# A change to a kernel

A Trainium2 kernel in Tile for eight cores. Each change is traced through the code before it is run; then its result is given, and at the end why.

## The inputs

From the reference program:

~~~python
D_MODEL = 1024
BATCH = 1
SEQ = 512
DEPTH = 1
CHUNK = 64
N_META = 16
N_PAD = CHUNK - N_META
EPS = 1e-6
SSD_EXPAND = 2
SSD_D_INNER = SSD_EXPAND * D_MODEL
SSD_HEAD_DIM = 64
SSD_N_HEADS = SSD_D_INNER // SSD_HEAD_DIM
SSD_N_GROUPS = 8
SSD_HEADS_PER_GROUP = SSD_N_HEADS // SSD_N_GROUPS
SSD_D_STATE = 128
SSD_CONV_W = 4
SSD_CONV_DIM = SSD_D_INNER + 2 * SSD_N_GROUPS * SSD_D_STATE
SC_WIDTH = D_MODEL
SC_CONV_W = 3
N_BRANCH = 2
PEER_HEADS = 8
PEER_N_KEYS = 128
PEER_N_EXPERTS = PEER_N_KEYS * PEER_N_KEYS
PEER_D_KEY = 256
PEER_HALF = PEER_D_KEY // 2
PEER_TOPK = 16
PEER_BLOCK = CHUNK
PROJ_SIZES = (
    SSD_D_INNER,
    SSD_D_INNER,
    SSD_N_GROUPS * SSD_D_STATE,
    SSD_N_GROUPS * SSD_D_STATE,
    SSD_N_HEADS,
    SC_WIDTH,
    SC_WIDTH,
    SC_WIDTH,
    N_BRANCH * D_MODEL,
)
PROJ_TOTAL = sum(PROJ_SIZES)
kernel_name = "hybrid_ssd_shortconv_peer_block"
~~~

The reference program's inputs, by name, type and shape, before any split over the cores:

~~~text
x: bfloat16 [1, 512, 1024]
meta_tokens: bfloat16 [16, 1024]
ln_mix: bfloat16 [1, 1024]
w_in: bfloat16 [1, 1024, 11296]
ssd_conv_w: bfloat16 [1, 4096, 4]
ssd_conv_b: bfloat16 [1, 4096]
ssd_dt_bias: bfloat16 [1, 32]
ssd_a_log: bfloat16 [1, 32]
ssd_d: bfloat16 [1, 32]
ssd_norm: bfloat16 [1, 2048]
ssd_w_out: bfloat16 [1, 2048, 1024]
sc_conv_w: bfloat16 [1, 1024, 3]
sc_w_out: bfloat16 [1, 1024, 1024]
w_o: bfloat16 [1, 1024, 1024]
ln_ffn: bfloat16 [1, 1024]
peer_w_q: bfloat16 [1, 1024, 2048]
peer_sub_keys: bfloat16 [1, 8, 2, 128, 128]
peer_u: bfloat16 [1, 16384, 1024]
peer_v: bfloat16 [1, 16384, 1024]
ln_final: bfloat16 [1024]
~~~

## The kernel

This version passes the check below. Parts that the changes do not touch are left out, as marked.

~~~python
import math
import concourse.bass as bass
from concourse import mybir
ACT = mybir.ActivationFunctionType
ALU = mybir.AluOpType
AX = mybir.AxisListType
BF = mybir.dt.bfloat16
F32 = mybir.dt.float32
I32 = mybir.dt.int32
GROUPS = [list(range(8))]
ALL = ("core_a", "core_b", "hbm")
def input_shard_spec():
    return {
        "peer_u": (None, ALL, None),
        "peer_v": (None, ALL, None),
        "ssd_norm": (None, ALL),
        "ssd_dt_bias": (None, ALL),
        "ssd_a_log": (None, ALL),
        "ssd_d": (None, ALL),
        "sc_conv_w": (None, ALL, None),
        "peer_w_q": (None, None, ALL),
        "peer_sub_keys": (None, ALL, None, None, None),
    }
def kernel(tc, ins, outs):
    nc = tc.nc
    out = outs[0]
    pid = nc.sync.partition_id()
    V, S, P, T = nc.vector, nc.scalar, nc.gpsimd, nc.tensor
    KB = 1024
    from contextlib import ExitStack
    with tc.sbuf_pool(name="big", bufs=1) as big, tc.sbuf_pool(name="cst", bufs=1) as cst, \
# ... lines 32 to 34 left out
        def bank(tag, dt=F32, n=512):
            return psp.tile([128, n], dt, name="b_" + tag, tag=tag, bufs=1 if tag in ("cv", "m") else 2)
        def at(name, shape, dt, off):
            return big.tile(shape, dt, name=name, offset=off)
# ... lines 39 to 58 left out
        for t in range(4):
            nc.sync.dma_start(out=xr[t][:], in_=x[0, t * 128:(t + 1) * 128, :])
        rows0 = cst.tile([8, 128], BF, name="rows0")
        nc.scalar.dma_start(out=rows0[:], in_=ins["ln_mix"][0, :].rearrange("(k p) -> k p", p=128))
        nc.scalar.dma_start(out=xm[:], in_=ins["meta_tokens"][:, :])
        rows = cst.tile([22, 128], BF, name="rows")
        hv = cst.tile([128, 3, 4], BF, name="hv")
        scw = cst.tile([128, 3], BF, name="scw")
        cwr = cst.tile([128, 4, 4], BF, name="cwr")
        def wload(dst, col):
            nc.sync.dma_start(out=dst, in_=w_in[0, :, col].rearrange("(k p) c -> p k c", p=128))
        wload(wA[:, :, 512:516], bass.ds(pid * 4 + 6144, 4))
        wload(wA[:, :, 0:256], bass.ds(pid * 256 + 2048, 256))
        nc.sync.dma_start(out=cwr[:, 0:2, :], in_=cw[0, bass.ds(pid * 256, 256), :].rearrange("(m p) k -> p m k", p=128))
        nc.sync.dma_start(out=rows[18:20, :], in_=cb[0, bass.ds(pid * 256, 256)].rearrange("(k p) -> k p", p=128))
        nc.sync.dma_start(out=rows[20:21, :], in_=cb[0, bass.ds(pid * 128 + 2048, 128)].rearrange("(k p) -> k p", p=128))
        nc.sync.dma_start(out=rows[21:22, :], in_=cb[0, bass.ds(pid * 128 + 3072, 128)].rearrange("(k p) -> k p", p=128))
        wload(wA[:, :, 256:384], bass.ds(pid * 128 + 4096, 128))
        nc.sync.dma_start(out=hv[:, 0, :], in_=ins["ssd_dt_bias"][0:1, :].to_broadcast([128, 4]))
        nc.sync.dma_start(out=hv[:, 1, :], in_=ins["ssd_a_log"][0:1, :].to_broadcast([128, 4]))
        nc.sync.dma_start(out=rows[0:8, :], in_=ins["ln_ffn"][0, :].rearrange("(k p) -> k p", p=128))
        nc.sync.dma_start(out=rows[8:16, :], in_=ins["ln_final"][:].rearrange("(k p) -> k p", p=128))
        nc.sync.dma_start(out=rows[16:18, :], in_=ins["ssd_norm"][0, :].rearrange("(k p) -> k p", p=128))
        wload(wA[:, :, 384:512], bass.ds(pid * 128 + 5120, 128))
        nc.sync.dma_start(out=cwr[:, 2, :], in_=cw[0, bass.ds(pid * 128 + 2048, 128), :])
        nc.sync.dma_start(out=cwr[:, 3, :], in_=cw[0, bass.ds(pid * 128 + 3072, 128), :])
        nc.sync.dma_start(out=hv[:, 2, :], in_=ins["ssd_d"][0:1, :].to_broadcast([128, 4]))
        nc.sync.dma_start(out=scw[:], in_=ins["sc_conv_w"][0, :, :])
        wload(wz[:], bass.ds(pid * 256, 256))
        wload(wsc[:, :, 128:256], bass.ds(pid * 128 + 7200, 128))
        wload(wsc[:, :, 256:384], bass.ds(pid * 128 + 8224, 128))
        wload(wsc[:, :, 0:128], bass.ds(pid * 128 + 6176, 128))
        wload(wg[:, :, 0:128], bass.ds(pid * 128 + 9248, 128))
        wload(wg[:, :, 128:256], bass.ds(pid * 128 + 10272, 128))
        x_own = at("x_own", [64, 1024], BF, 96 * KB)
        nc.sync.dma_start(out=x_own[:], in_=x[0, bass.ds(pid * 64, 64), :])
        for q in range(4):
            nc.sync.dma_start(out=w_out[:, q * 4:(q + 1) * 4, :],
                              in_=ins["ssd_w_out"][0, q * 512:(q + 1) * 512, :].rearrange("(k p) d -> p k d", p=128))
        for q in range(2):
            nc.sync.dma_start(out=w_sc[:, q * 4:(q + 1) * 4, :],
                              in_=ins["sc_w_out"][0, q * 512:(q + 1) * 512, :].rearrange("(k p) d -> p k d", p=128))
        ident = cst.tile([128, 128], BF, name="ident")
        P.memset(ident[:], 0.0)
        P.affine_select(out=ident[:], in_=ident[:], compare_op=ALU.not_equal, fill=1.0, base=0,
                        pattern=[[-1, 128]], channel_multiplier=1)
        mhalf = cst.tile([128, 4], F32, name="mhalf")
        P.memset(mhalf[:], -0.5)
        trif = cst.tile([128, 128], F32, name="trif")
        P.memset(trif[:], 1.0)
        P.affine_select(out=trif[:], in_=trif[:], compare_op=ALU.is_ge, fill=0.0, base=0,
                        pattern=[[1, 128]], channel_multiplier=-1)
        negm = cst.tile([128, 4, 128], BF, name="negm")
        P.memset(negm[:], 0.0)
        P.affine_select(out=negm[:], in_=negm[:], compare_op=ALU.is_ge, fill=-30000.0, base=0,
                        pattern=[[0, 4], [1, 128]], channel_multiplier=-1)
        onesb = cst.tile([128, 128], BF, name="onesb")
        P.memset(onesb[:], 1.0)
        onesf = cst.tile([128, 128], F32, name="onesf")
        P.memset(onesf[:], 1.0)
        iotaI = cst.tile([128, 128], I32, name="iotaI")
        P.iota(iotaI[:], pattern=[[1, 128]], base=0, channel_multiplier=0)
        pt = bank("f", BF, 1024)
        T.transpose(pt[:, 0:8], rows0[:], ident[0:8, 0:8])
        ln_mix = cst.tile([128, 8], F32, name="ln_mix")
        V.tensor_copy(out=ln_mix[:], in_=pt[:, 0:8])
        pm = bank("m")
        pdt = pm[:, 0:20]
        pmv = pm[:, 32:128].rearrange("p (j t) -> p j t", j=6)
        junk2 = at("junk2", [128, 1024], BF, E0)
        xin = xr + [xm]
        rsl = {}
        def stat(t):
            xt, np_ = xin[t], 16 if t == 4 else 128
            ss = p1.tile([128, 1], F32, name="ss", bufs=5)
            rs = rsl[t] = p1.tile([128, 1], F32, name="rs", bufs=5)
            if t in (1, 4):
                V.tensor_tensor_reduce(out=junk2[0:np_], in0=xt[0:np_], in1=xt[0:np_], scale=1.0 / 1024, scalar=1e-6,
                                       op0=ALU.mult, op1=ALU.add, accum_out=ss[0:np_])
            else:
                S.activation(out=junk[0:np_], in_=xt[0:np_], func=ACT.Square, scale=1.0 / 32, accum_out=ss[0:np_])
                P.tensor_scalar(ss[0:np_], ss[0:np_], 1e-6, None, ALU.add)
            return P.tensor_tensor(out=rs[0:np_], in0=ss[0:np_], in1=mhalf[0:np_, 0:1], op=ALU.pow)
        pts = {}
        def scale(t):
            xt, np_ = xin[t], 16 if t == 4 else 128
            V.tensor_scalar(xt[0:np_], xt[0:np_], rsl[t][0:np_], None, ALU.mult)
            nv = 5 if t < 4 else 8
            pa = bank("s", BF, 1024)
            pb = bank("f", BF, 1024) if t < 4 else None
            for k in range(8):
                T.transpose((pa if k < nv else pb)[:, k * np_:(k + 1) * np_], xt[0:np_, k * 128:(k + 1) * 128],
                            ident[0:np_, 0:np_])
            pts[t] = pa, pb
        def evac(t):
            np_, col = (16, 0) if t == 4 else (128, 16 + 128 * t)
            nv = 5 if t < 4 else 8
            pa, pb = pts[t]
            ev = V.tensor_tensor(out=xnT[:, 0:nv, col:col + np_],
                                 in0=pa[:, 0:nv * np_].rearrange("p (k t) -> p k t", k=nv),
                                 in1=ln_mix[:, 0:nv].unsqueeze(2).to_broadcast([128, nv, np_]), op=ALU.mult)
            for k in range(nv, 8):
                S.activation(out=xnT[:, k, col:col + np_], in_=pb[:, k * np_:(k + 1) * np_], func=ACT.Copy,
                             scale=ln_mix[:, k:k + 1])
            return ev
        with tc.manual_schedule(engines={mybir.EngineType.DVE, mybir.EngineType.Pool}):
            stat(0)
            stat(1)
# ... lines 167 to 179 left out
        def dtmm(c, np_, lo):
            for k in range(8):
                T.matmul(pdt[0:np_, c * 4:c * 4 + 4], xnT[:, k, lo:lo + np_], wA[:, k, 512:516],
                         start=(k == 0), stop=(k == 7))
        with tc.issue_after(ev3.ins):
            identf = cst.tile([128, 128], F32, name="identf")
            V.tensor_copy(out=identf[:], in_=ident[:])
            trib = cst.tile([128, 128], BF, name="trib")
            V.tensor_copy(out=trib[:], in_=trif[:])
            iotab = cst.tile([128, 128], BF, name="iotab")
            V.tensor_copy(out=iotab[:], in_=iotaI[:])
            sel = cst.tile([128, 16], BF, name="sel")
            with nc.allow_low_precision(reason="0/1 selection, exact"):
                V.tensor_reduce(out=sel[:], in_=ident[:].rearrange("p (r i) -> p i r", i=16), axis=AX.X, op=ALU.add)
        cwh = cst.tile([128, 16], F32, name="cwh")
        V.tensor_scalar(cwh[:], cwr[:].rearrange("p j k -> p (j k)"), 0.5, None, ALU.mult)
        pt = bank("f", BF, 1024)
        T.transpose(pt[:, 0:22], rows[:], ident[0:22, 0:22])
        vecs = cst.tile([128, 22], F32, name="vecs")
        V.tensor_copy(out=vecs[:], in_=pt[:, 0:22])
        ln_ffn = vecs[:, 0:8]
        normg = vecs[:, 16:18]
        cbh = cst.tile([128, 4], F32, name="cbh")
        V.tensor_scalar(cbh[:], vecs[:, 18:22], 0.5, None, ALU.mult)
        hvf = cst.tile([128, 3, 4], F32, name="hvf")
        V.tensor_copy(out=hvf[:], in_=hv[:])
# ... lines 206 to 208 left out
        dD = cst.tile([128, 4, 128], BF, name="dD")
        dcw = at("dcw", [128, 8, 128], BF, 106 * KB)
        with tc.issue_after(last_pow.ins):
            for k in range(8):
                P.tensor_scalar(dcw[:, k, :], ident[:], cwh[:, 8 + k:9 + k], None, ALU.mult)
            for h in range(4):
                P.tensor_scalar(dD[:, h, :], ident[:], hvf[:, 2, h:h + 1], None, ALU.mult)
        dtr = cst.tile([128, 5, 4], F32, name="dtr")
        V.memset(dtr[:], 0.0)
        V.tensor_tensor(out=dtr[:, 0:4, :], in0=pdt[:, 0:16].rearrange("p (c h) -> p c h", c=4),
                        in1=hvf[:, 0, :].unsqueeze(1).to_broadcast([128, 4, 4]), op=ALU.add)
        V.tensor_tensor(out=dtr[0:16, 4, :], in0=pdt[0:16, 16:20], in1=hvf[0:16, 0, :], op=ALU.add)
        dta = cst.tile([128, 5, 4], F32, name="dta")
        ea = cst.tile([128, 4], F32, name="ea")
        S.activation(out=ea[:], in_=hvf[:, 1, :], func=ACT.Exp)
        S.activation(out=dta[:], in_=dtr[:], func=ACT.Abs)
        S.activation(out=dta[:], in_=dta[:], func=ACT.Exp, scale=-1.0)
        S.activation(out=dta[:], in_=dta[:], func=ACT.Ln, bias=1.0)
        dt = cst.tile([128, 5, 4], F32, name="dt")
        V.scalar_tensor_tensor(out=dt[:], in0=dtr[:], scalar=0.0, in1=dta[:], op0=ALU.max, op1=ALU.add)
        adt = cst.tile([128, 5, 4], F32, name="adt")
        V.scalar_tensor_tensor(out=adt[:], in0=dt[:], scalar=-1.0, in1=ea[:].unsqueeze(1).to_broadcast([128, 5, 4]),
                               op0=ALU.mult, op1=ALU.mult)
        def proj(ps, w, n=1):
            w_ = 512 // n
            for t in range(n):
                for k in range(8):
                    mm = T.matmul(ps[:, t * w_:(t + 1) * w_], w[:, k, :], xnT[:, k, 16 + t * w_:16 + (t + 1) * w_],
                             start=(k == 0), stop=(k == 7))
            return mm
        def projm(j, w):
            for k in range(8):
                T.matmul(pmv[:, j, :], w[:, k, :], xnT[:, k, 0:16], start=(k == 0), stop=(k == 7))
        cv = []
        pres = []
        for j in range(4):
            w = wA[:, :, j * 128:(j + 1) * 128]
            ps = bank("pj")
            mm = proj(ps, w, 2 if j == 0 else 1)
            if j == 2:
                lastp = mm
            projm(j, w)
            pre = p1.tile([128, 531], BF, name="pre") if j < 2 else at(f"pre{j}", [128, 531], BF, (96 + 2 * j) * KB)
            P.memset(pre[:, 0:3], 0.0)
            S.activation(out=pre[:, 3:19], in_=pmv[:, j, :], func=ACT.Copy)
            S.activation(out=pre[:, 19:531], in_=ps[:], func=ACT.Copy)
            pres.append(pre)
        for j in range(4):
            pre = pres[j]
            c = p1.tile([128, 528], BF, name=f"cv{j}", bufs=1)
            t = at(f"ct{j}", [128, 528], F32, E0 + 2112 * (j % 2))
            if j < 2:
                S.activation(out=t[:], in_=pre[:, 3:531], func=ACT.Identity, scale=cwh[:, j * 4 + 3:j * 4 + 4],
                             bias=cbh[:, j:j + 1])
                for k in range(3):
                    V.scalar_tensor_tensor(out=t[:], in0=pre[:, k:k + 528], scalar=cwh[:, j * 4 + k:j * 4 + k + 1],
                                           in1=t[:], op0=ALU.mult, op1=ALU.add)
            else:
                pc = bank("cv" if j == 2 else "pj")
                pcm = pm[:, 128 + 16 * j:144 + 16 * j]
                for k in range(4):
# ... lines 270 to 278 left out
        with tc.high_priority():
            ahi = cst.tile([128, 16], BF, name="ahi")
            alo = cst.tile([128, 16], BF, name="alo")
            adt2 = adt[:].rearrange("p c h -> p (c h)")
            pac = bank("s")
            with tc.issue_after(lastp.ins):
                T.matmul(pac[:, 0:16], trif[:], adt2[:, 0:16], start=True, stop=True)
                T.matmul(pac[0:16, 16:20], trif[0:16, 0:16], adt2[0:16, 16:20], start=True, stop=True)
                T.matmul(pac[:, 20:36], onesf[:], adt2[:, 0:16], start=True, stop=True)
                T.matmul(pac[:, 36:40], onesf[0:16, :], adt2[0:16, 16:20], start=True, stop=True)
            V.tensor_copy(out=ahi[:], in_=adt2[:, 0:16])
            V.tensor_tensor(out=alo[:], in0=adt2[:, 0:16], in1=ahi[:], op=ALU.subtract)
            nacum = cst.tile([128, 20], F32, name="nacum")
            V.memset(nacum[:], 0.0)
            V.tensor_scalar(nacum[:, 0:16], pac[:, 0:16], -1.0, None, ALU.mult)
            V.tensor_scalar(nacum[0:16, 16:20], pac[0:16, 16:20], -1.0, None, ALU.mult)
            ldt = cst.tile([128, 16], F32, name="ldt")
            V.tensor_scalar(ldt[:], dt[:].rearrange("p c h -> p (c h)")[:, 0:16], 1e-30, None, ALU.max)
            S.activation(out=ldt[:], in_=ldt[:], func=ACT.Ln)
            bL = cst.tile([128, 16], F32, name="bL")
            V.tensor_tensor(out=bL[:], in0=ldt[:], in1=nacum[:, 0:16], op=ALU.add)
            wend = cst.tile([128, 20], F32, name="wend")
            V.memset(wend[:], 0.0)
            V.tensor_tensor(out=wend[:, 0:16], in0=pac[:, 20:36], in1=nacum[:, 0:16], op=ALU.add)
            V.tensor_tensor(out=wend[0:16, 16:20], in0=pac[0:16, 36:40], in1=nacum[0:16, 16:20], op=ALU.add)
            S.activation(out=wend[:], in_=wend[:], func=ACT.Exp)
            V.tensor_tensor(out=wend[:], in0=wend[:], in1=dt[:].rearrange("p c h -> p (c h)"), op=ALU.mult)
            etot = cst.tile([128, 20], F32, name="etot")
            S.activation(out=etot[:], in_=pac[:, 20:40], func=ACT.Exp)
            eac = cst.tile([128, 16], F32, name="eac")
            S.activation(out=eac[:], in_=nacum[:, 0:16], func=ACT.Exp, scale=-1.0)
        Lx = p1.tile([128, 4, 4, 128], BF, name="Lx", bufs=1)
        for c in range(4):
            pseg = bank("s")
            T.matmul(pseg[:], ident[:], negm[:].rearrange("p h l -> p (h l)"), start=True, stop=False)
            for h in range(4):
                i = c * 4 + h
                sl = pseg[:, h * 128:(h + 1) * 128]
                T.matmul(sl, ahi[:, i:i + 1].to_broadcast([128, 128]), trib[:], start=False, stop=False)
                T.matmul(sl, alo[:, i:i + 1].to_broadcast([128, 128]), trib[:], start=False, stop=(h == 3))
            for h in range(4):
                i = c * 4 + h
                S.activation(out=Lx[:, c, h, :], in_=pseg[:, h * 128:(h + 1) * 128], func=ACT.Exp,
                             bias=bL[:, i:i + 1])
        ysend = cst.tile([128, 8, 2, 64], BF, name="ysend")
        gsend = cst.tile([128, 8, 3, 64], BF, name="gsend")
        def chunk_T(c):
            n = 128 if c < 4 else 16
            pt = bank("pj", BF, 1024)
            for j in range(3):
                src = cv[j][:, 16 + 128 * c:144 + 128 * c] if c < 4 else cv[j][:, 0:16]
                T.transpose(pt[0:n, j * 128:(j + 1) * 128], src, ident[:])
            xsT = p1.tile([128, 384], BF, name="xsT", bufs=5)
            S.activation(out=xsT[0:n], in_=pt[0:n, 0:384], func=ACT.Copy)
            xw = p1.tile([128, 256], BF, name="xw", bufs=2)
            P.tensor_tensor(out=xw[0:n].rearrange("p (h q) -> p h q", h=4),
                            in0=xsT[0:n, 0:256].rearrange("p (h q) -> p h q", h=4),
                            in1=wend[0:n, c * 4:c * 4 + 4].unsqueeze(2).to_broadcast([n, 4, 64]), op=ALU.mult)
            ps = bank("s")
            T.matmul(ps[:, 0:256], xsT[0:n, 256:384], xw[0:n], start=True, stop=True)
            return xsT, ps
        pcb = bank("cv")
        for c in range(4):
            cs_ = slice(16 + 128 * c, 144 + 128 * c)
            T.matmul(pcb[:, 128 * c:128 * c + 128], cv[2][:, cs_], cv[3][:, cs_], start=True, stop=True)
        cbb = p1.tile([128, 512], BF, name="cbb", bufs=1)
        S.activation(out=cbb[:], in_=pcb[:], func=ACT.Copy)
        st = None
        stb, xsTs = [], []
        for c in (4, 0, 1, 2, 3):
            if c == 3:
                pt = bank("pj", BF, 1024)
                for j in range(2):
                    T.transpose(pt[:, j * 128:(j + 1) * 128], cv[j][:, 400:528], ident[:])
                xsT = p1.tile([128, 384], BF, name="xsT", bufs=5)
                S.activation(out=xsT[:, 0:256], in_=pt[:, 0:256], func=ACT.Copy)
            else:
                xsT, ps = chunk_T(c)
                st2 = p1.tile([128, 256], F32, name="st", bufs=2)
                if st is None:
                    V.tensor_copy(out=st2[:], in_=ps[:, 0:256])
                else:
                    V.tensor_tensor(out=st2[:].rearrange("p (h q) -> p h q", h=4),
                                    in0=st[:].rearrange("p (h q) -> p h q", h=4),
                                    in1=etot[:, c * 4:c * 4 + 4].unsqueeze(2).to_broadcast([128, 4, 64]), op=ALU.mult)
                    V.tensor_tensor(out=st2[:], in0=st2[:], in1=ps[:, 0:256], op=ALU.add)
                sb = p1.tile([128, 256], BF, name="stb", bufs=4)
                S.activation(out=sb[:], in_=st2[:], func=ACT.Copy)
                stb.append(sb)
                st = st2
            if c < 4:
                xsTs.append(xsT)
                V.tensor_tensor(out=Lx[:, c], in0=Lx[:, c],
                                in1=cbb[:, 128 * c:128 * c + 128].unsqueeze(1).to_broadcast([128, 4, 128]),
                                op=ALU.mult)
        zs = []
        for cc in range(2):
# ... lines 376 to 381 left out
            z_ = p1.tile([128, 512], BF, name="zs", bufs=2)
            zt_ = zt if cc == 0 else at("zt1", [128, 512], F32, E0 + 8352)
            S.activation(out=zt_[:], in_=pz[:], func=ACT.Tanh, scale=0.5)
            V.scalar_tensor_tensor(out=z_[:], in0=zt_[:], scalar=1.0, in1=pz[:], op0=ALU.add, op1=ALU.mult)
            zs.append(z_)
        for c in range(4):
            py = bank("pj")
            xsT = xsTs[c]
            for h in range(4):
                hs = slice(h * 64, h * 64 + 64)
                T.matmul(py[:, hs], Lx[:, c, h, :], xsT[:, hs], start=True, stop=False)
                T.matmul(py[:, hs], dD[:, h, :], xsT[:, hs], start=False, stop=True)
            T.matmul(py[:, 256:512], cv[3][:, 16 + 128 * c:144 + 128 * c], stb[c][:], start=True, stop=True)
            y = p1.tile([128, 256], F32, name="y")
            V.tensor_tensor(out=y[:].rearrange("p (h q) -> p h q", h=4),
                            in0=py[:, 256:512].rearrange("p (h q) -> p h q", h=4),
                            in1=eac[:, c * 4:c * 4 + 4].unsqueeze(2).to_broadcast([128, 4, 64]), op=ALU.mult)
            V.tensor_tensor(out=y[:], in0=y[:], in1=py[:, 0:256], op=ALU.add)
            P.tensor_tensor(out=y[:], in0=y[:], in1=zs[c // 2][:, (c % 2) * 256:(c % 2) * 256 + 256], op=ALU.mult)
            yj = p1.tile([128, 256], BF, name="yj", bufs=1)
            ss = p1.tile([128, 1], F32, name="yss")
            S.activation(out=yj[:], in_=y[:], func=ACT.Square, accum_out=ss[:])
            V.tensor_scalar(ss[:], ss[:], 1.0 / 256, 4e-6, ALU.mult, ALU.add)
            rs = p1.tile([128, 1], F32, name="yrs")
            P.tensor_tensor(out=rs[:], in0=ss[:], in1=mhalf[:, 0:1], op=ALU.pow)
            yn = p1.tile([128, 256], BF, name="yn")
            V.tensor_scalar(yn[:], y[:], rs[:], None, ALU.mult)
            pt = bank("cv", BF, 1024)
            for m in range(2):
                T.transpose(pt[:, m * 128:(m + 1) * 128], yn[:, m * 128:(m + 1) * 128], ident[:])
                last_y = S.activation(out=ysend[:, 2 * c:2 * c + 2, m, :],
                             in_=pt[:, m * 128:(m + 1) * 128].rearrange("p (s t) -> p s t", s=2),
                             func=ACT.Copy, scale=normg[:, m:m + 1])
        projm(4, wsc[:, :, 128:256])
        projm(5, wsc[:, :, 256:384])
        scwf = cst.tile([128, 3], F32, name="scwf")
        V.tensor_copy(out=scwf[:], in_=scw[:])
        pc1 = bank("f")
        proj(pc1, wsc[:, :, 128:256])
        S.activation(out=scs[:, 0:16], in_=pmv[:, 4, :], func=ACT.Copy)
        S.activation(out=scs[:, 16:528], in_=pc1[:], func=ACT.Copy)
        pc2 = bank("f")
        proj(pc2, wsc[:, :, 256:384])
        V.tensor_tensor(out=sp[:, 0:2], in0=scs[:, 14:16], in1=pmv[:, 5, 14:16], op=ALU.mult)
        V.tensor_tensor(out=sp[:, 2:514], in0=scs[:, 16:528], in1=pc2[:], op=ALU.mult)
        S.activation(out=sq[:], in_=sp[:, 0:512], func=ACT.Copy, scale=scwf[:, 0:1])
        for k in range(1, 3):
            V.scalar_tensor_tensor(out=sq[:], in0=sp[:, k:k + 512], scalar=scwf[:, k:k + 1], in1=sq[:],
# ... lines 430 to 432 left out
        V.tensor_tensor(out=gsend[:, :, 0, :], in0=sq[:].rearrange("p (s t) -> p s t", s=8),
                        in1=pc3[:].rearrange("p (s t) -> p s t", s=8), op=ALU.mult)
        for m in range(2):
            pg = bank("f")
            proj(pg, wg[:, :, m * 128:(m + 1) * 128])
            last_g = S.activation(out=gsend[:, :, 1 + m, :], in_=pg[:].rearrange("p (s t) -> p s t", s=8), func=ACT.Tanh,
                         scale=0.5)
        pt = bank("f", BF, 1024)
        for k in range(8):
            T.transpose(pt[:, k * 64:(k + 1) * 64], x_own[:, k * 128:(k + 1) * 128], ident[0:64, 0:64])
        xoT = cst.tile([128, 512], BF, name="xoT")
        V.tensor_copy(out=xoT[:], in_=pt[:, 0:512])
        ph1.close()
        ph2 = ExitStack()
        wk = ph2.enter_context(tc.sbuf_pool(name="p2", bufs=1, reuse_waits="tile"))
        def tt2():
            return wk.tile([128, 512], F32, name="t2k", tag="t2k", bufs=3)
        grecv = at("grecv", [128, 8, 3, 64], BF, E0 + 10400)
        with tc.collective(replica_groups=GROUPS, shared_outs=[grecv[:]], sems=1, stream="g") as cc:
            inc = cc.remote_dma_broadcast_einops(grecv[:], gsend[:], remote_sem=cc.sems[0],
                                                 rearrange="R p S m t -> S p R m t")
            cc.wait_inc(cc.sems[0], inc, acquire=[grecv[:]])
        yrecv = at("yrecv", [128, 8, 2, 64], BF, E0 + 8352)
        with tc.collective(replica_groups=GROUPS, shared_outs=[yrecv[:]], sems=1) as cc:
            inc = cc.remote_dma_broadcast_einops(yrecv[:], ysend[:], remote_sem=cc.sems[0],
                                                 rearrange="R p S m t -> S p R m t")
            cc.wait_inc(cc.sems[0], inc, acquire=[yrecv[:]])
        u, v = ins["peer_u"], ins["peer_v"]
        urs = [at(f"ur{i}", [128, 1024], BF, (128 + 2 * i) * KB) for i in range(16)]
        UTs = [at(f"UT{i}", [128, 8, 128], BF, (96 + 2 * i) * KB) for i in range(16)]
        def uload(i):
            return nc.sync.dma_start(out=urs[i][:], in_=u[0, i * 128:(i + 1) * 128, :])
        def utrans(i, on_v=False, tag="f"):
            pt = bank(tag, BF, 1024)
            for k in range(8):
                T.transpose(pt[:, k * 128:(k + 1) * 128], urs[i][:, k * 128:(k + 1) * 128], ident[:])
            dst = UTs[i][:].rearrange("p a b -> p (a b)")
            if on_v:
                V.tensor_copy(out=dst, in_=pt[:])
            else:
                S.activation(out=dst, in_=pt[:], func=ACT.Copy)
        def after(dma, mm):
            tc.add_manual_dep(dma.ins, mm.ins.name,
                              mybir.DependencyInfo(mybir.DependencyClass.Sync, mybir.DependencyReason.DATA),
                              reason="keep the DMA queues free for the exchange")
            return dma
        for q in range(4):
            nc.sync.dma_start(out=w_o[:, q * 2:(q + 1) * 2, :],
                              in_=ins["w_o"][0, q * 256:(q + 1) * 256, :].rearrange("(k p) d -> p k d", p=128))
        w_q = cst.tile([128, 8, 256], BF, name="w_q")
        nc.sync.dma_start(out=w_q[:], in_=ins["peer_w_q"][0].rearrange("(k p) c -> p k c", p=128))
        kraw = cst.tile([128, 2, 128], BF, name="kraw")
        nc.sync.dma_start(out=kraw[:], in_=ins["peer_sub_keys"][0, 0].rearrange("j k d -> k j d"))
        for i in range(16):
            dma = uload(i)
            if i > 1:
                after(after(dma, last_y), last_g)
        keysT = cst.tile([128, 2, 128], BF, name="keysT")
        pt = bank("f", BF, 1024)
        for j in range(2):
            T.transpose(pt[:, j * 128:(j + 1) * 128], kraw[:, j, :], ident[:])
        with tc.issue_after(last_y.ins):
            S.activation(out=keysT[:].rearrange("p a b -> p (a b)"), in_=pt[:, 0:256], func=ACT.Copy)
            for i in range(2):
                utrans(i)
        m1 = tt2()
        mg = wk.tile([128, 512], BF, name="mg")
        for hh in range(2):
            pss = bank("pj" if hh == 0 else "s")
            for j in range(4):
                jj = hh * 4 + j
                for k in range(16):
                    mm = T.matmul(pss[:, j * 64:(j + 1) * 64], w_out[:, k, jj * 128:(jj + 1) * 128],
                                  yrecv[:, k // 2, k % 2, :], start=(k == 0), stop=(k == 15))
            cs_ = slice(hh * 256, hh * 256 + 256)
            V.scalar_tensor_tensor(out=m1[:, cs_].rearrange("p (a b) -> p a b", a=4),
                                   in0=grecv[:, hh * 4:hh * 4 + 4, 1, :], scalar=1.0,
                                   in1=pss[:, 0:256].rearrange("p (a b) -> p a b", a=4), op0=ALU.add, op1=ALU.mult)
        psc = bank("pj")
        for j in range(8):
            for k in range(8):
                mm = T.matmul(psc[:, j * 64:(j + 1) * 64], w_sc[:, k, j * 128:(j + 1) * 128], grecv[:, k, 0, :],
                         start=(k == 0), stop=(k == 7))
        m2 = tt2()
        V.scalar_tensor_tensor(out=m2[:].rearrange("p (a b) -> p a b", a=8), in0=grecv[:, :, 2, :], scalar=1.0,
                               in1=psc[:].rearrange("p (a b) -> p a b", a=8), op0=ALU.add, op1=ALU.mult)
        V.tensor_tensor(out=mg[:, 0:256], in0=m1[:, 0:256], in1=m2[:, 0:256], op=ALU.add)
        V.tensor_tensor(out=mg[:, 256:512], in0=m1[:, 256:512], in1=m2[:, 256:512], op=ALU.add)
        with tc.issue_after(mm.ins):
            for i in range(2, 4):
                utrans(i)
        pws = [bank("cv"), bank("s")]
        for j in range(8):
            for k in range(8):
                mm = T.matmul(pws[j // 4][:, (j % 4) * 64:(j % 4 + 1) * 64], w_o[:, k, j * 128:(j + 1) * 128],
                              mg[:, k * 64:(k + 1) * 64], start=(k == 0), stop=(k == 7))
        with tc.issue_after(mm.ins):
            for i in range(4, 6):
                utrans(i)
        hT = wk.tile([128, 8, 64], F32, name="hT")
        hT2 = hT[:].rearrange("p a b -> p (a b)")
        hsq = wk.tile([128, 512], BF, name="hsq")
        for hh in range(2):
            cs_ = slice(hh * 256, hh * 256 + 256)
            V.scalar_tensor_tensor(out=hT2[:, cs_], in0=pws[hh][:, 0:256], scalar=0.5, in1=xoT[:, cs_], op0=ALU.mult,
                                   op1=ALU.add)
            V.tensor_tensor(out=hsq[:, cs_], in0=hT2[:, cs_], in1=hT2[:, cs_], op=ALU.mult)
        pn = bank("m")
        for k in range(8):
            mm = T.matmul(pn[0:64, 0:1], hsq[:, k * 64:(k + 1) * 64], onesb[:, 0:1], start=(k == 0), stop=(k == 7))
        ms = wk.tile([64, 1], F32, name="ms")
        msi = V.tensor_scalar(ms[:], pn[0:64, 0:1], 1.0 / 1024, 1e-6, ALU.mult, ALU.add)
        r2 = wk.tile([64, 1], F32, name="r2")
        P.tensor_tensor(out=r2[:], in0=ms[:], in1=mhalf[0:64, 0:1], op=ALU.pow)
        hg = tt2()
        with tc.issue_after(msi.ins):
            V.tensor_tensor(out=hg[:].rearrange("p (a b) -> p a b", a=8), in0=hT[:],
                            in1=ln_ffn.unsqueeze(2).to_broadcast([128, 8, 64]), op=ALU.mult)
        dg = wk.tile([64, 64], F32, name="dg")
        V.tensor_scalar(dg[:], identf[0:64, 0:64], r2[:], None, ALU.mult)
        with tc.issue_after(mm.ins):
            utrans(6)
        mm = T.matmul(pn[:, 64:128], onesf[0:64, :], dg[:], start=True, stop=True)
        x2T = wk.tile([128, 8, 64], BF, name="x2T")
        x2i = V.tensor_tensor(out=x2T[:], in0=hg[:].rearrange("p (a b) -> p a b", a=8),
                        in1=pn[:, 64:128].unsqueeze(1).to_broadcast([128, 8, 64]), op=ALU.mult)
        x2all = at("x2all", [128, 8, 8, 64], BF, 24 * KB)
        with tc.collective(replica_groups=GROUPS, shared_outs=[x2all[:]], sems=1) as cc:
            inc = cc.remote_dma_broadcast_einops(x2all[:], x2T[:], remote_sem=cc.sems[0],
                                                 repeat="R p k t -> S p R k t")
            cc.wait_inc(cc.sems[0], inc, acquire=[x2all[:]])
        with tc.issue_after(mm.ins):
            for i in range(7, 16):
                tag = "f" if i in (7, 8, 11, 12, 15) else "s"
                if i in (7, 9, 11, 14):
                    utrans(i, False, tag)
                else:
                    with tc.issue_after(x2i.ins):
                        utrans(i, True, tag)
        qT = at("qT", [128, 2, 4, 2, 64], BF, 20 * KB)
        sv = wk.tile([128, 4, 2, 16], F32, name="sv")
        sb_ = at("sbits", [128, 8, 128], I32, 0)
        for j in range(2):
            pq = bank("pj")
            for k in range(8):
                mm = T.matmul(pq[:], w_q[:, k, j * 128:(j + 1) * 128], x2all[:, :, k, :], start=(k == 0), stop=(k == 7))
                if (j, k) == (0, 0):
                    gate2 = mm
            S.activation(out=qT[:, j].rearrange("p r h t -> p h r t"),
                         in_=pq[:].rearrange("p (h r t) -> p h r t", h=2, r=4), func=ACT.Copy)
        for hh in range(2):
            pscore = bank("s")
            for pj in range(4):
                pr, j = hh * 2 + pj // 2, pj % 2
                T.matmul(pscore[:, pj * 128:(pj + 1) * 128], qT[:, j, pr].rearrange("p h t -> p (h t)"),
                         keysT[:, j, :], start=True, stop=True)
            V.scalar_tensor_tensor(out=sb_[:, hh * 4:hh * 4 + 4, :],
                                   in0=pscore[:].bitcast(I32).rearrange("p (a b) -> p a b", a=4), scalar=-128,
                                   in1=iotaI[:].unsqueeze(1).to_broadcast([128, 4, 128]),
                                   op0=ALU.bitwise_and, op1=ALU.bitwise_or)
            sbf = sb_[:].bitcast(F32)
            for pj in range(4):
                pr, j, i = hh * 2 + pj // 2, pj % 2, hh * 4 + pj
                V.max(out=sv[:, pr, j, 0:8], in_=sbf[:, i, :])
                sw_ = wk.tile([128, 128], F32, name="swork", bufs=2)
# ... lines 598 to 601 left out
        ix1 = wk.tile([128, 4, 16], I32, name="ix1", bufs=1)
        ix2 = wk.tile([128, 4, 16], I32, name="ix2", bufs=1)
        V.tensor_scalar(ix1[:], svi[:, :, 0, :], 127, 7, ALU.bitwise_and, ALU.logical_shift_left)
        V.tensor_scalar(ix2[:], svi[:, :, 1, :], 127, None, ALU.bitwise_and)
        s1c = wk.tile([128, 4, 16], F32, name="s1c", bufs=1)
        s2c = wk.tile([128, 4, 16], F32, name="s2c", bufs=1)
        V.scalar_tensor_tensor(out=s1c[:], in0=sv[:, :, 0, :], scalar=-0.0625,
                               in1=sv[:, :, 0, 0:1].to_broadcast([128, 4, 16]), op0=ALU.add, op1=ALU.subtract)
        V.tensor_tensor(out=s2c[:], in0=sv[:, :, 1, :], in1=sv[:, :, 1, 0:1].to_broadcast([128, 4, 16]),
                        op=ALU.subtract)
        cand = wk.tile([128, 4, 53], F32, name="cand", bufs=1)
        cidx = wk.tile([128, 4, 53], I32, name="cidx", bufs=1)
        off = 0
        for a0, na, nb in ((0, 1, 16), (1, 1, 8), (2, 3, 5), (5, 3, 2), (8, 8, 1)):
            def blk(t, lo=off, na=na, nb=nb):
                return t[:, :, lo:lo + na * nb].rearrange("p r (a b) -> p r a b", a=na)
            def A_(t, a0=a0, na=na, nb=nb):
                return t[:, :, a0:a0 + na].unsqueeze(3).to_broadcast([128, 4, na, nb])
            def B_(t, na=na, nb=nb):
                return t[:, :, 0:nb].unsqueeze(2).to_broadcast([128, 4, na, nb])
            V.tensor_tensor(out=blk(cand), in0=A_(s1c), in1=B_(s2c), op=ALU.add)
            V.tensor_tensor(out=blk(cidx), in0=A_(ix1), in1=B_(ix2), op=ALU.bitwise_or)
            off += na * nb
        comb = wk.tile([128, 4, 53], I32, name="comb", bufs=1)
        V.scalar_tensor_tensor(out=comb[:], in0=cand[:].bitcast(I32), scalar=-16384, in1=cidx[:],
                               op0=ALU.bitwise_and, op1=ALU.bitwise_or)
        cbf = comb[:].bitcast(F32)
        tv = wk.tile([128, 4, 16], F32, name="tv", bufs=1)
        cw2 = wk.tile([128, 4, 53], F32, name="cw2", bufs=1)
# ... lines 631 to 636 left out
        j1 = wk.tile([128, 64], I32, name="j1", bufs=1)
        j2 = wk.tile([128, 64], I32, name="j2", bufs=1)
# ... lines 639 to 641 left out
        ge = wk.tile([128, 4, 16], F32, name="ge")
        S.activation(out=ge[:].rearrange("p a b -> p (a b)"), in_=tv[:].rearrange("p a b -> p (a b)"), func=ACT.Exp)
        P3 = wk.tile([128, 3, 64], BF, name="P3")
        V.tensor_copy(out=P3[:, 0, :], in_=j1[:])
        V.tensor_copy(out=P3[:, 1, :], in_=j2[:])
        gs = wk.tile([128, 4], F32, name="gs")
        V.tensor_reduce(out=gs[:], in_=ge[:], axis=AX.X, op=ALU.add)
        V.reciprocal(out=gs[:], in_=gs[:])
        V.tensor_tensor(out=P3[:, 2, :].rearrange("p (a b) -> p a b", a=4), in0=ge[:],
                        in1=gs[:].unsqueeze(2).to_broadcast([128, 4, 16]), op=ALU.mult)
        pt = bank("s", BF, 1024)
        for i in range(3):
            for hp in range(2):
                hs = slice(hp * 64, hp * 64 + 64)
                T.transpose(pt[hs, i * 64:(i + 1) * 64], P3[hs, i, :], ident[hs, hs])
        jb = wk.tile([128, 192], BF, name="jb")
        V.tensor_copy(out=jb[:], in_=pt[:, 0:192])
        jr = wk.tile([128, 192], BF, name="jr")
        with tc.collective(replica_groups=GROUPS, shared_outs=[jr[:]], sems=1, stream="g") as cc:
            inc = cc.remote_dma_broadcast_einops(jr[:], jb[:], remote_sem=cc.sems[0], rearrange="R (S p) f -> S (R p) f")
            cc.wait_inc(cc.sems[0], inc, acquire=[jr[:]])
        jT = wk.tile([128, 3, 64], F32, name="jT")
        V.tensor_copy(out=jT[:].rearrange("p a b -> p (a b)"), in_=jr[:])
        Gsq = [at(f"Gs{q}", [128, 8, 16, 16], BF, (80 + 4 * q) * KB) for q in range(4)]
        Grq = [at(f"Gr{q}", [128, 8, 16, 16], BF, (128 + 4 * q) * KB) for q in range(4)]
        AB = {}
        def onehot(q):
            Ah = at(f"Ah{q}", [128, 16, 128], BF, (8 + 8 * (q % 2)) * KB)
            Bh = at(f"Bh{q}", [128, 16, 128], BF, (12 + 8 * (q % 2)) * KB)
            AB[q] = Ah, Bh
            for tt in range(16):
                t = q * 16 + tt
                (P if tt % 2 else V).tensor_scalar(Bh[:, tt, :], iotab[:], jT[:, 1, t:t + 1], None, ALU.is_equal)
                V.tensor_scalar(Ah[:, tt, :], iotab[:], jT[:, 0, t:t + 1], jT[:, 2, t:t + 1], ALU.is_equal, ALU.mult)
        def gpiece(q):
            Ah, Bh = AB[q]
            Gsv = Gsq[q][:].rearrange("p c i t -> p (c i) t")
            for t4 in range(4):
                pg = bank("s")
                for tt in range(4):
                    t = t4 * 4 + tt
                    T.matmul(pg[:, tt * 128:(tt + 1) * 128], Bh[:, t, :], Ah[:, t, :], start=True, stop=True)
                S.activation(out=Gsv[:, :, t4 * 4:t4 * 4 + 4], in_=pg[:].rearrange("p (t c) -> p c t", t=4),
                             func=ACT.Copy)
# ... lines 686 to 709 left out
        mark = wk.tile([1, 16], BF, name="mark")
        all_gates = P.tensor_copy(out=mark[:], in_=Grq[3][0:1, 0, 0, :])
        after(nc.sync.dma_start(out=lnf[:], in_=ins["ln_final"][:].unsqueeze(0).to_broadcast([16, 1024])), mm)
# ... lines 713 to 728 left out
            def reduce_scatter(ff, fr):
                with tc.collective(replica_groups=GROUPS, shared_outs=[fr], sems=1, stream="f") as cc:
                    inc = cc.remote_dma_broadcast_einops(fr, ff, remote_sem=cc.sems[0],
                                                         rearrange="R (S p) f -> S (R p) f")
                    cc.wait_inc(cc.sems[0], inc, acquire=[fr])
# ... lines 734 to 778 left out
        class Tail:
            def __init__(self, q):
                self.q = q
                self.acc = wk.tile([16, 2], F32, name="acc", bufs=2)
                self.oj = at(f"oj{q}", [16, 1024], BF, (12 + 8 * (q % 2)) * KB)
                self.og = at(f"og{q}", [16, 1024], F32, (8 + 8 * (q % 2)) * KB)
                self.pr = [bank("s"), bank("s")]
                if q == 3:
                    for hh in range(2):
                        T.matmul(self.pr[hh][0:16, :], ident[0:64, 16 * q:16 * q + 16],
                                 hhi[:, hh * 512:hh * 512 + 512], start=True, stop=False)
# ... lines 790 to 802 left out
            def finish(self):
                q, og, acc = self.q, self.og, self.acc
                mf = wk.tile([16, 1], F32, name="mf", bufs=2)
# ... lines 806 to 808 left out
                rf = wk.tile([16, 1], F32, name="rf", bufs=2)
                P.tensor_tensor(out=rf[:], in0=mf[:], in1=mhalf[0:16, 0:1], op=ALU.pow)
                ot = wk.tile([16, 1024], BF, name="ot", bufs=2)
# ... lines 812 to 823 left out
        def tail(q, fr):
            t_ = Tail(q)
            for hh in range(2):
                t_.half(hh, fr[:, hh * 512:hh * 512 + 512])
            t_.finish()
# ... lines 829 to 834 left out
~~~

## The check

Each version is built for the chip and then run in the instruction-level simulator with its race detector on. The run must end, and the outputs must be finite and agree with the reference within bounds. A version can fail by a data race, a semaphore race, a deadlock, NaN or inf, wrong values, a read of memory that it has not written, or a refusal by the build. The simulator fills memory that was never written with NaN and refuses most reads of bytes that still belong to an earlier tile. Tile gives a tile its slot at its first write; tiles of one tag take their slots in the order in which the code first writes them, while other ready work may be reordered; a deadlock over slots is found when the kernel is built.

## Change 1, to the kernel above

~~~diff
--- before.py
+++ after.py
@@ -108,10 +108,6 @@
         P.memset(trif[:], 1.0)
         P.affine_select(out=trif[:], in_=trif[:], compare_op=ALU.is_ge, fill=0.0, base=0,
                         pattern=[[1, 128]], channel_multiplier=-1)
-        negm = cst.tile([128, 4, 128], BF, name="negm")
-        P.memset(negm[:], 0.0)
-        P.affine_select(out=negm[:], in_=negm[:], compare_op=ALU.is_ge, fill=-30000.0, base=0,
-                        pattern=[[0, 4], [1, 128]], channel_multiplier=-1)
         onesb = cst.tile([128, 128], BF, name="onesb")
         P.memset(onesb[:], 1.0)
         onesf = cst.tile([128, 128], F32, name="onesf")
@@ -310,16 +306,17 @@
         Lx = p1.tile([128, 4, 4, 128], BF, name="Lx", bufs=1)
         for c in range(4):
             pseg = bank("s")
-            T.matmul(pseg[:], ident[:], negm[:].rearrange("p h l -> p (h l)"), start=True, stop=False)
             for h in range(4):
                 i = c * 4 + h
                 sl = pseg[:, h * 128:(h + 1) * 128]
-                T.matmul(sl, ahi[:, i:i + 1].to_broadcast([128, 128]), trib[:], start=False, stop=False)
-                T.matmul(sl, alo[:, i:i + 1].to_broadcast([128, 128]), trib[:], start=False, stop=(h == 3))
+                T.matmul(sl, ahi[:, i:i + 1].to_broadcast([128, 128]), trib[:], start=True, stop=False)
+                T.matmul(sl, alo[:, i:i + 1].to_broadcast([128, 128]), trib[:], start=False, stop=True)
             for h in range(4):
                 i = c * 4 + h
                 S.activation(out=Lx[:, c, h, :], in_=pseg[:, h * 128:(h + 1) * 128], func=ACT.Exp,
                              bias=bL[:, i:i + 1])
+            P.affine_select(out=Lx[:, c], in_=Lx[:, c], compare_op=ALU.is_ge, fill=0.0, base=0,
+                            pattern=[[0, 4], [1, 128]], channel_multiplier=-1)
         ysend = cst.tile([128, 8, 2, 64], BF, name="ysend")
         gsend = cst.tile([128, 8, 3, 64], BF, name="gsend")
         def chunk_T(c):
@@ -479,22 +476,13 @@
         for q in range(4):
             nc.sync.dma_start(out=w_o[:, q * 2:(q + 1) * 2, :],
                               in_=ins["w_o"][0, q * 256:(q + 1) * 256, :].rearrange("(k p) d -> p k d", p=128))
+        for i in range(16):
+            after(uload(i), last_y)
         w_q = cst.tile([128, 8, 256], BF, name="w_q")
-        nc.sync.dma_start(out=w_q[:], in_=ins["peer_w_q"][0].rearrange("(k p) c -> p k c", p=128))
+        after(nc.sync.dma_start(out=w_q[:], in_=ins["peer_w_q"][0].rearrange("(k p) c -> p k c", p=128)), last_y)
         kraw = cst.tile([128, 2, 128], BF, name="kraw")
-        nc.sync.dma_start(out=kraw[:], in_=ins["peer_sub_keys"][0, 0].rearrange("j k d -> k j d"))
-        for i in range(16):
-            dma = uload(i)
-            if i > 1:
-                after(after(dma, last_y), last_g)
+        after(nc.sync.dma_start(out=kraw[:], in_=ins["peer_sub_keys"][0, 0].rearrange("j k d -> k j d")), last_y)
         keysT = cst.tile([128, 2, 128], BF, name="keysT")
-        pt = bank("f", BF, 1024)
-        for j in range(2):
-            T.transpose(pt[:, j * 128:(j + 1) * 128], kraw[:, j, :], ident[:])
-        with tc.issue_after(last_y.ins):
-            S.activation(out=keysT[:].rearrange("p a b -> p (a b)"), in_=pt[:, 0:256], func=ACT.Copy)
-            for i in range(2):
-                utrans(i)
         m1 = tt2()
         mg = wk.tile([128, 512], BF, name="mg")
         for hh in range(2):
@@ -519,7 +507,7 @@
         V.tensor_tensor(out=mg[:, 0:256], in0=m1[:, 0:256], in1=m2[:, 0:256], op=ALU.add)
         V.tensor_tensor(out=mg[:, 256:512], in0=m1[:, 256:512], in1=m2[:, 256:512], op=ALU.add)
         with tc.issue_after(mm.ins):
-            for i in range(2, 4):
+            for i in range(2):
                 utrans(i)
         pws = [bank("cv"), bank("s")]
         for j in range(8):
@@ -527,7 +515,7 @@
                 mm = T.matmul(pws[j // 4][:, (j % 4) * 64:(j % 4 + 1) * 64], w_o[:, k, j * 128:(j + 1) * 128],
                               mg[:, k * 64:(k + 1) * 64], start=(k == 0), stop=(k == 7))
         with tc.issue_after(mm.ins):
-            for i in range(4, 6):
+            for i in range(2, 4):
                 utrans(i)
         hT = wk.tile([128, 8, 64], F32, name="hT")
         hT2 = hT[:].rearrange("p a b -> p (a b)")
@@ -551,7 +539,7 @@
         dg = wk.tile([64, 64], F32, name="dg")
         V.tensor_scalar(dg[:], identf[0:64, 0:64], r2[:], None, ALU.mult)
         with tc.issue_after(mm.ins):
-            utrans(6)
+            utrans(4)
         mm = T.matmul(pn[:, 64:128], onesf[0:64, :], dg[:], start=True, stop=True)
         x2T = wk.tile([128, 8, 64], BF, name="x2T")
         x2i = V.tensor_tensor(out=x2T[:], in0=hg[:].rearrange("p (a b) -> p a b", a=8),
@@ -562,13 +550,17 @@
                                                  repeat="R p k t -> S p R k t")
             cc.wait_inc(cc.sems[0], inc, acquire=[x2all[:]])
         with tc.issue_after(mm.ins):
-            for i in range(7, 16):
-                tag = "f" if i in (7, 8, 11, 12, 15) else "s"
-                if i in (7, 9, 11, 14):
+            for n, i in enumerate(range(5, 16)):
+                tag = "s" if n % 4 in (2, 3) else "f"
+                if n in (0, 2, 4, 7, 10):
                     utrans(i, False, tag)
                 else:
                     with tc.issue_after(x2i.ins):
                         utrans(i, True, tag)
+            pt = bank("f", BF, 1024)
+            for j in range(2):
+                mm = T.transpose(pt[:, j * 128:(j + 1) * 128], kraw[:, j, :], ident[:])
+            V.tensor_copy(out=keysT[:].rearrange("p a b -> p (a b)"), in_=pt[:, 0:256])
         qT = at("qT", [128, 2, 4, 2, 64], BF, 20 * KB)
         sv = wk.tile([128, 4, 2, 16], F32, name="sv")
         sb_ = at("sbits", [128, 8, 128], I32, 0)
~~~

### Trace

1. Hunks in order.
 - Setup: `negm` and its two Pool writes go.
 - `Lx` loop: the `negm` matmul goes. Each head slice of `pseg` (tag "s", one bank, 4 × 128 fp32) becomes its own group. `P.affine_select` on `Lx[:, c]` is added.
 - Loads: 16 `uload`s now precede `w_q` and `kraw`, all after `last_y`; the `last_g` edge goes. The `keysT` transposes and the first two `utrans` leave this place.
 - `utrans` indices: after `psc` 0–1, after `pws` 2–3, beside `pn` 4, then 5–15 with a new tag and engine pattern.
 - `keysT`: tag "f", now at the end of that block, copied by Vector.

2. Mask geometry. Old: `pattern=[[0, 4], [1, 128]], channel_multiplier=-1`, `is_ge`, keeping l − p ≥ 0. The new select uses the same pattern on `Lx[:, c]`, shape [128, 4, 128]. For p=5: l=4 gives −1 and is filled with 0, l=5 gives 0 and is kept, l=127 is kept. The old masked entry was exp(−30000 + …) = 0, so the two results agree. The operand is SBUF bf16, so the PSUM ban for GpSimd does not apply.

3. PSUM groups. For h=0, `ahi` with `start=True` clears the bank's bits and overwrites columns 0–127, then `alo` with `start=False` adds onto bits just set. For h=1, `start=True` clears the bits of the whole 2 KiB bank, as the Trainium skill states for PSUM, but not the data; group 0 is already complete. h=3 is the same. Nothing is added to a slice after a later clear, provided the order stands.

4. Could the four `ahi` matmuls be issued before any `alo`, since tile `alo` is computed one Vector instruction after `ahi`? Then the clears of h=1..3 would make `alo` of h=0..2 overwrite. All eight matmuls write one PSUM tile in one bank. Dependencies there are kept per bank, and two TensorE instructions on one bank get queue order. The Trainium skill states that matmuls start and complete in program order. So the sequence ahi, alo, ahi, alo holds. The value in each slice is acum_l, with two terms as before.

5. Is there an infinity from the unmasked exponent? The masked half is now evaluated as exp(acum_l − acum_s + ln dt) with l < s, and `adt` is negative, so acum_l − acum_s is positive. With dt near 0.7 and a rate of 1, 127 steps give about 88, at the edge of fp32. With small dt it stays far below. The drawn values of `ssd_dt_bias` and `ssd_a_log` are not printed. If an infinity does appear, it sits only where l < p, and the select replaces it by the fill; it does not multiply. The next reader, `V.tensor_tensor(out=Lx[:, c], ...)` with `cbb`, then sees 0. The output stays finite. A checker that flags intermediate infinities would remain a risk.

6. Ordering on `Lx`: ScalarE writes four slices, Pool reads and writes `Lx[:, c]`, Vector multiplies it, then TensorE reads it. All are tracked tile accesses on different engines, so waits are generated. Pool's neighbours: the `xw` product touches other tiles. In-place selection keeps each partition on its own Q7 core, so there is no cross-core read.

7. Removed `negm`: its only printed reader was the removed matmul. Lines left out are stated not to be touched.

8. Loads. The `last_g` edge carried the reason "keep the DMA queues free for the exchange". Does any memory rely on it? The `urs` occupy 128–160 KiB as placed tiles. An earlier tile there is released by its own readers, and the load waits on that through tracking, not through the manual edge. The previous i=0,1 loads had no manual edge at all.

9. Can the sync queue block on `last_y` for ever? `last_y` is the last ScalarE write into `ysend`. It needs `zs`, `py` and `Lx`, all fed by DMAs traced earlier (`wA`, `wz`, `hv`, `cwr`). Nothing it needs is loaded after the `uload`s: `w_q` is first read in `pq`, `kraw` in the moved transposes. There is no cycle, within a core or through the exchange, since `ysend` completion itself precedes the y exchange.

10. `UT` timing. Each `UT{i}` is now written at the same place or later than before (i=0,1 after `psc`, 2–3 after `pws`, 4 at `pn`, 5–6 in the last block). No placed tile at 96–128 KiB is overwritten earlier than it was.

11. Slots in the last block. n=0..10 is i=5..15. Tag "f": n=0(S), 1(V), 4(S), 5(V), 8(V), 9(V), then the `keysT` bank. Tag "s": n=2(S), 3(V), 6(V), 7(S), 10(S), then `pscore`. Two slots each. First trip on "f": i=5 needs a slot left by i=3 or 4, both evacuated by ScalarE with no further wait. Middle: n=4 needs n=0 or n=1 freed, n=5 needs one more of n=0, 1 and 4, and of these only n=1's Vector copy follows `x2i`. `x2i` needs the `pn` matmul `mm`, and every transpose here has an edge behind that `mm`. So TensorE never blocks ahead of what `x2i` needs. Last: the `keysT` bank needs n=8 or n=9, each a Vector copy after `x2i`; `pscore` needs n=7 or n=10, ScalarE copies. On "s" the earlier `pss` and `pws[1]` are released by `m1` and `hT2`, both before `x2i`. No ring forms.

12. `mm` is rebound to the `kraw` transpose inside the block. `issue_after(mm.ins)` took its instruction on entry. The later printed use of `mm` follows the `pq` loop, which rebinds it. `gate2` is unaffected.

13. `keysT`: Vector reads bf16 from PSUM, which VectorE allows for any dtype, and writes SBUF [128, 256]. The bank's columns 0–255 are written by two transposes. The reader in the score loop comes later in code and is tracked. Nothing printed reads `keysT` earlier.

14. Weighing. The group clear in step 3 is closed by program order in one bank, and the slot order by step 11. The riskiest new access is the exponent over the masked half, closed by `affine_select(... fill=0.0 ...)` before the multiply by `cbb`. What remains is a possible intermediate infinity, depending on inputs not printed. The forecast is a pass.

Verdict before the run: it passes the check (chance of passing: 80 in 100).

### Result

The version produced NaN or inf.

~~~text
concourse.bass_interp.WorkerFailure: Worker process crashed during simulation: 1 (exit code 1), 3 (exit code 1), 4 (exit code 1), 8 (exit code 1)
Worker 1 raised bass_rust.NonfiniteError: dt.float32@b_s_572_set:[[512, 128], [1, 128]]_acted has 2 nonfinite elements, 0.01220703125%
(The other workers' errors are in this exception's `raised`, and on stderr.)
~~~

## Trying a fix

Step 5 named this infinity. The message's `b_s` pattern, 128 partitions by 128 elements, is one `pseg` slice entering `Exp`; 2 of 16384 results are nonfinite, the printed 0.0122%. The select comes too late, so a repair must bound pattern plus `bL` before `Exp`, leaving kept entries unchanged.

~~~diff
--- before.py
+++ after.py
@@ -314,6 +314,7 @@
             for h in range(4):
                 i = c * 4 + h
-                S.activation(out=Lx[:, c, h, :], in_=pseg[:, h * 128:(h + 1) * 128], func=ACT.Exp,
-                             bias=bL[:, i:i + 1])
+                sl = pseg[:, h * 128:(h + 1) * 128]
+                V.tensor_scalar(sl, sl, bL[:, i:i + 1], 30.0, ALU.add, ALU.min)
+                S.activation(out=Lx[:, c, h, :], in_=sl, func=ACT.Exp)
             P.affine_select(out=Lx[:, c], in_=Lx[:, c], compare_op=ALU.is_ge, fill=0.0, base=0,
                             pattern=[[0, 4], [1, 128]], channel_multiplier=-1)
~~~

Vector adds the bias in PSUM fp32 and caps the sum at 30, so `Exp` stays near 1e13 at most. Kept entries have an argument of at most ln dt, far below the cap, and keep their value. Vector and ScalarE alternate on one bank, which Tile orders, and no PSUM space is added. The risks are the mixed pointer and immediate scalars, and a fault in the moved loads or transposes that the crash hid; both look modest. Chance of passing: 82 in 100.

The patched version passed the check.

The run confirms that bounding the argument before `Exp` cures the overflow; the patched version was not run on a chip. The late mask and the moved loads and transposes stay. The patch gives up the fused bias: 16 Vector instructions now stand between TensorE and ScalarE. A broadcast add of `bL` and one cap over the whole `pseg` bank, once per chunk, should bound the argument too; that form was not run.

## Why change 1 failed

fp32 Exp overflows above about 88.7, so under this check an argument that can exceed that must be bounded before the activation that evaluates it. The check lists "NaN or inf" as a failure and does not limit it to the outputs. Before the change, the `negm` matmul put -30000 on every entry with l < p, so Exp gave 0 there.

On a chip only the checker objects: the infinite entries lie in the half that the select replaces by 0 before the multiply by `cbb`.

The trace in hindsight. Step 5 found the right place and then let it go. It put 127 steps at "about 88, at the edge of fp32", and closed with "A checker that flags intermediate infinities would remain a risk." The check's wording made that risk one to be counted. What remained was the size of dt·`ea`, and the forecast of a pass needed it to be small, without support. The sign was already certain from `scalar=-1.0` in `adt`.

Step 14 is wrong that `affine_select(... fill=0.0 ...)` closes the risk of the exponent: it protects the multiply by `cbb`, but it runs after the infinity exists. The step then names the intermediate infinity as remaining and still forecasts a pass.

The group order in steps 3 and 4 and the slot order in step 11 hold on recount. The patched version keeps these groups, the select, the moved loads and the `utrans` edits, and it passed in the simulator.

To carry over. When a causal mask moves from before an Exp to after it, bound the argument over the masked half as well where it can pass about 88: with negative decays it can grow large and positive there, and this check rejects an infinity even where a later select overwrites it.
